# A change to a kernel

A Trainium2 kernel in Tile. Each change is traced through the code before it is run; then its result is given, and at the end why.

## The inputs

From the reference program:

~~~python
D_MODEL = 1024
BATCH = 1
SEQ = 256
DEPTH = 2
HEAD_DIM = 64
N_HEADS_MOBA = 6
N_HEADS_MLA = 4
N_HEADS_FOX = 6
MOBA_BLOCK = 256
MOBA_TOPK = 3
MOBA_Q_BLOCK = 32
Q_BLOCK = 128
MLA_Q_RANK = 256
MLA_KV_RANK = 128
MLA_NOPE_DIM = 64
MLA_ROPE_DIM = 32
MLA_V_DIM = 64
MLA_QK_DIM = MLA_NOPE_DIM + MLA_ROPE_DIM
ROPE_THETA = 10000.0
T5_BUCKETS = 32
T5_MAX_DIST = 1024
D_FF = 2816
CONV_WIDTH = 3
NORM_EPS = 1e-6
NEG_INF = -1e30
W_MOBA = N_HEADS_MOBA * HEAD_DIM
W_MLA = N_HEADS_MLA * MLA_V_DIM
W_FOX = N_HEADS_FOX * HEAD_DIM
MIX_WIDTH = W_MOBA + W_MLA + W_FOX
PROJ_SIZES = (W_MOBA, W_MOBA, W_MOBA, MLA_Q_RANK, MLA_KV_RANK, MLA_ROPE_DIM, W_FOX, W_FOX, W_FOX, N_HEADS_FOX)
PROJ_COLS = sum(PROJ_SIZES)
kernel_name = "hymba_moba_mla_fox_convffn"
_drawn_inputs = setup_inputs
def setup_inputs(seed: int = 0) -> dict:
    key = jax.random.key(seed)
    ks = jax.random.split(key, 20)
    f32 = jnp.float32
    def nrm(k, shape, fan_in):
        return jax.random.normal(k, shape, f32) * (fan_in ** -0.5)
    def gain(k, shape):
        return 1.0 + 0.1 * jax.random.normal(k, shape, f32)
    L = DEPTH
    return {
        "x": jax.random.normal(ks[0], (BATCH, SEQ, D_MODEL), f32),
        "rel_bias": 0.5 * jax.random.normal(ks[1], (T5_BUCKETS, N_HEADS_MOBA), f32),
        "ln_mix_pre": gain(ks[2], (L, D_MODEL)),
        "ln_mix_post": gain(ks[3], (L, D_MODEL)),
        "ln_ffn_pre": gain(ks[4], (L, D_MODEL)),
        "ln_ffn_post": gain(ks[5], (L, D_MODEL)),
        "w_in": nrm(ks[6], (L, D_MODEL, PROJ_COLS), D_MODEL),
        "b_f": 2.0 + 0.5 * jax.random.normal(ks[7], (L, N_HEADS_FOX), f32),
        "q_norm": gain(ks[8], (L, MLA_Q_RANK)),
        "kv_norm": gain(ks[9], (L, MLA_KV_RANK)),
        "w_uq": nrm(ks[10], (L, MLA_Q_RANK, N_HEADS_MLA * MLA_QK_DIM), MLA_Q_RANK),
        "w_ukv": nrm(ks[11], (L, MLA_KV_RANK, N_HEADS_MLA * (MLA_NOPE_DIM + MLA_V_DIM)), MLA_KV_RANK),
        "w_o": nrm(ks[12], (L, MIX_WIDTH, D_MODEL), MIX_WIDTH),
        "w_up": nrm(ks[13], (L, D_MODEL, 2 * D_FF), D_MODEL),
        "conv_w": nrm(ks[14], (L, CONV_WIDTH, 2 * D_FF), CONV_WIDTH),
        "conv_b": 0.01 * jax.random.normal(ks[15], (L, 2 * D_FF), f32),
        "w_down": nrm(ks[16], (L, D_FF, D_MODEL), D_FF),
    }
def setup_inputs(seed=0):
    import zlib
    import numpy as np
    out = dict(_drawn_inputs(seed))
    spreads = {}
    factors = {'conv_b': 4.448}
    for name, (base, spread) in spreads.items():
        noise = np.random.default_rng([zlib.crc32(name.encode()), seed]).standard_normal(out[name].shape)
        drawn = base * np.exp(spread * noise) if base else spread * noise
        out[name] = __import__('jax').numpy.asarray(drawn.astype(out[name].dtype))
    for name, factor in factors.items():
        out[name] = (out[name] * factor).astype(out[name].dtype)
    return out
~~~

## The kernel

This version passes the check below.

~~~python
import math
from contextlib import ExitStack
import numpy as np
import concourse.bass as bass
import concourse.tile as tile
from concourse import mybir
from concourse._compat import with_exitstack
F32 = mybir.dt.float32
F32R = mybir.dt.float32r
AF = mybir.ActivationFunctionType
ALU = mybir.AluOpType
AX = mybir.AxisListType
D = 1024
S = 256
L = 2
HA, HB, HC = 6, 4, 6
PCOLS = 2726
FF = 2816
NJ = FF // 128
EXP_SET, GELU_SET = "natural_log_exp_and_others", "gelu_apprx_tanh_and_others"
NI = NJ // 2
AHEAD = 6
WBUFS = 8
RBUFS = 5
SKEW = 4
EPS = 1e-6
NEG = -1e30
QK = 96
C_U, C_M, C_R = 0, 128, 384
C_W = C_R + 2 * 96
def _consts():
    d = np.zeros((128, 256 + C_W), np.float32)
    c = d[:, 256:]
    p = np.arange(128)
    d[p, p] = 1.0
    c[:, C_U:C_U + 128] = (p[:, None] <= p[None, :])
    d[p, 128 + 127 - p] = 1.0
    j = np.arange(256)
    c[:, C_M:C_M + 256] = np.where(j[None, :] <= p[:, None] + 128, 0.0, NEG)
    inv = (np.float32(10000.0) ** (-np.arange(16, dtype=np.float32) / np.float32(16))).astype(np.float32)
    ang = np.arange(S, dtype=np.float32)[:, None] * inv[None, :]
    cos, sin = np.cos(ang).astype(np.float32), np.sin(ang).astype(np.float32)
    s = np.float32(QK ** -0.5)
    for t in range(2):
        r = slice(t * 128, (t + 1) * 128)
        tab = np.concatenate([cos[r], cos[r], sin[r], cos[r] * s, cos[r] * s, sin[r] * s], axis=1)
        c[:, C_R + t * 96:C_R + (t + 1) * 96] = tab
    n = np.arange(S)
    large = 16 + (np.log(np.maximum(n, 1).astype(np.float32) / np.float32(16))
                  / np.float32(math.log(64)) * np.float32(16)).astype(np.int32)
    bucket = np.where(n < 16, n, np.minimum(large, 31))
    oh = np.zeros((32, 256), np.float32)
    oh[bucket[255 - n], n] = 1.0
    return d, oh
@with_exitstack
def kernel_body(ctx: ExitStack, tc: tile.TileContext, x, rel_bias, ln_mix_pre, ln_mix_post,
                             ln_ffn_pre, ln_ffn_post, w_in, b_f, q_norm, kv_norm, w_uq, w_ukv, w_o,
                             w_up, conv_w, conv_b, w_down, cst_d, oh_d, out):
    nc = tc.nc
    pool = lambda n, b, **k: ctx.enter_context(tc.tile_pool(name=n, bufs=b, **k))
    const = pool("const", 1)
    raw = pool("raw", RBUFS)
    wpool = pool("wpool", WBUFS)
    xtp = pool("xtp", 2)
    q4 = pool("q4", 7)
    lay = pool("lay", 1)
    work = pool("work", 2)
    small = pool("small", 4)
    wk_p = pool("wkp", 8, space=bass.MemoryType.PSUM)
    drm = pool("drm", 1, space=bass.MemoryType.DRAM)
    def wk():
        return wk_p.tile([128, 512], F32, name="wk")
    def acc():
        return [wk(), wk()]
    def t2(shape, dt=F32):
        return work.tile(shape, dt, name="t2", bufs=4)
    def bcast(ap, n):
        return bass.AP(tensor=ap.tensor, offset=ap.offset, ap=[[0, 128], [1, n]])
    def feat_pair():
        xx = xtp.tile([128, 8, 2, S], F32R, name="xx")
        return xx[:, :, 0, :], xx[:, :, 1, :]
    def both(ah, k):
        a = ah[:, k, :]
        p = [list(v) for v in a.ap]
        p[-1][1] = 2 * S
        return bass.AP(tensor=a.tensor, offset=a.offset, ap=p)
    def tok(t):
        return slice(t * 128, t * 128 + 128)
    xt = [const.tile([128, D], F32, name=f"x{t}") for t in range(2)]
    x_v = x.rearrange("b (t p) d -> (b t) p d", p=128)
    cst = const.tile([128, C_W], F32, name="cst")
    ident = const.tile([128, 128], F32, name="ident")
    def gain(ap):
        g = lay.tile([128, D], F32, name="gain", bufs=2)
        nc.sync.dma_start(g, bcast(ap, D))
        return g
    ctx.enter_context(tc.manual_schedule())
    g0 = work.tile([128, D], F32, name="g0", tag="scr", bufs=2)
    nc.gpsimd.memset(g0, 0.0)
    oh = work.tile([32, 256 + HA], F32, name="oh", tag="pr", bufs=4)
    for c in (slice(0, 512), slice(512, 1024)):
        nc.sync.dma_start(xt[0][:, c], x_v[0][:, c])
    nc.scalar.dma_start(ident, cst_d[:, 0:128])
    nc.scalar.dma_start(g0[0:1, :], ln_mix_pre[0:1])
    ones = work.tile([128, 128], F32, name="ones", tag="pr", bufs=4)
    nc.vector.memset(ones, 0.0)
    nc.vector.memset(ones[0:1, :], 1.0)
    warm = t2([128, 512])
    nc.vector.memset(warm, 0.0)
    mhalf = const.tile([128, 1], F32, name="mhalf")
    nc.vector.memset(mhalf, -0.5)
    epsb = const.tile([128, 1], F32, name="epsb")
    nc.vector.memset(epsb, EPS)
    umat = cst[:, C_U:C_U + 128]
    onec = const.tile([128, 1], F32, name="onec")
    nc.vector.memset(onec, 1.0)
    onem = onec.to_broadcast([128, 128])
    mask = cst[:, C_M:C_M + 256]
    wps = wk()
    nc.tensor.matmul(wps, ones, warm, start=True, stop=True)
    gps0 = acc()
    for i in range(2):
        nc.tensor.matmul(gps0[i], ones, g0[:, 512 * i:512 * i + 512], start=True, stop=True)
    def plan():
        for l in range(L):
            wi = w_in[l].rearrange("(k p) c -> p k c", p=128)
            def nat_slabs(nm, c0, n):
                for h in range(4):
                    yield (l, nm, h), (wi[:, 2 * h:2 * h + 2, c0:c0 + n], (2, n))
            def qk_slabs(nm, c0):
                for i in range(6):
                    k = 4 * (i % 2)
                    yield (l, nm, i), (wi[:, k:k + 4, c0 + 256 * (i // 2):c0 + 256 * (i // 2) + 256], (4, 256))
            yield from nat_slabs("c", 1152, 416)
            yield from nat_slabs("v", 768, 384)
            qa_ = list(qk_slabs("qa", 0))
            yield from qa_[:2]
            yield (l, "uq", 0), (w_uq[l].rearrange("(k p) c -> p k c", p=128), (2, 384))
            yield (l, "uk", 0), (w_ukv[l], (512,))
            yield from qa_[2:]
            yield from nat_slabs("f", 2336, 390)
            yield from qk_slabs("qc", 1568)
            wo = w_o[l].rearrange("(k p) c -> k p c", p=128)
            for i in range(8):
                yield (l, "o", i), (wo[i], (1024,))
            wu = w_up[l].rearrange("(k p) c -> p k c", p=128)
            wd = w_down[l].rearrange("(k p) c -> k p c", p=128)
            for i in range(NI + 1):
                if i < 2:
                    for h in range(4):
                        yield (l, "gu", 4 * i + h), ([wu[:, 2 * h:2 * h + 2, c0 + 256 * i:c0 + 256 * i + 256]
                                                      for c0 in (0, FF)], (2, 2, 256))
                elif i < NI:
                    for nm, c0 in (("g", 0), ("u", FF)):
                        for h in range(2):
                            yield (l, nm, 2 * i + h), (wu[:, 4 * h:4 * h + 4, c0 + 256 * i:c0 + 256 * i + 256],
                                                       (4, 256))
                if i:
                    for a in range(2):
                        yield (l, "d", 2 * i - 2 + a), (wd[2 * i - 2 + a], (1024,))
    slabs = list(plan())
    index = {k: i for i, (k, _) in enumerate(slabs)}
    loaded = {}
    nxt = [0]
    staged = []
    nxd = [0]
    done = [0]
    left = [{"d": 4}.get(k[1], 2) for k, _ in slabs]
    hold = [False]
    def shaped(t, shp):
        v = t[:, :int(np.prod(shp))]
        if len(shp) == 3:
            return v.rearrange("p (a g b) -> p a g b", g=shp[1], b=shp[2])
        return v if len(shp) == 1 else v.rearrange("p (a b) -> p a b", b=shp[-1])
    def fetch(upto=10 ** 6, eng=None):
        while nxd[0] < min(nxt[0] + RBUFS, len(slabs), upto):
            _, (src, shp) = slabs[nxd[0]]
            nxd[0] += 1
            st = raw.tile([128, 1024], F32, name="st")
            if len(shp) == 3:
                for g in range(2):
                    nc.sync.dma_start(shaped(st, shp)[:, :, g, :], src[g])
            else:
                (eng or nc.sync).dma_start(shaped(st, shp), src)
            staged.append(st)
    lows = []
    extra = {}
    apart = set()
    def hi_next():
        key, (_, shp) = slabs[nxt[0]]
        nxt[0] += 1
        n = int(np.prod(shp))
        st = staged.pop(0)
        if key in extra:
            h, lo = extra.pop(key)
            apart.add(key)
            done[0] += 1
        else:
            h = wpool.tile([128, 1024], F32R, name="wh")
            lo = wpool.tile([128, 1024], F32R, name="wl")
        nc.scalar.activation(h[:, :n], st[:, :n], AF.Copy)
        lows.append((h, lo, st, n))
        loaded[key] = (shaped(h, shp), shaped(lo, shp))
    def hi_room():
        if nxt[0] < len(slabs) and nxt[0] - done[0] < WBUFS:
            hi_next()
    def lo_next():
        if lows:
            h, lo, st, n = lows.pop(0)
            nc.vector.tensor_tensor(lo[:, :n], st[:, :n], h[:, :n].bitcast(F32), op=ALU.subtract)
    def split_next():
        hi_next()
        lo_next()
    def convert(upto):
        fetch()
        while lows:
            lo_next()
        while nxt[0] <= min(upto, len(slabs) - 1) and nxt[0] - done[0] < WBUFS:
            split_next()
            fetch()
    def slab(key):
        i = index[key]
        convert(i if hold[0] else i + AHEAD)
        assert key in loaded, key
        left[i] -= 1
        done[0] += left[i] == 0 and key not in apart
        return loaded[key]
    def mm3(o, stat, mov, start, stop):
        nc.tensor.matmul(o, stat[0], mov[0], start=start, stop=False)
        nc.tensor.matmul(o, stat[0], mov[1], start=False, stop=False)
        nc.tensor.matmul(o, stat[1], mov[0], start=False, stop=stop)
    def mm3s(o, pairs, start, stop):
        n = len(pairs)
        for i, (stat, mov) in enumerate(pairs):
            nc.tensor.matmul(o, stat[0], mov[0], start=start and i == 0, stop=False)
            nc.tensor.matmul(o, stat[0], mov[1], start=False, stop=False)
        for i, (stat, mov) in enumerate(pairs):
            nc.tensor.matmul(o, stat[1], mov[0], start=False, stop=stop and i == n - 1)
    def split(src, dh, dl):
        nc.scalar.activation(dh, src, AF.Copy)
        nc.vector.tensor_tensor(dl, src, dh.bitcast(F32), op=ALU.subtract)
    def rstd(ms):
        r = small.tile([128, 1], F32, name="r")
        nc.gpsimd.tensor_tensor(r, ms, epsb, op=ALU.add)
        nc.gpsimd.tensor_tensor(r, r, mhalf, op=ALU.pow)
        return r
    HALF = (slice(0, 512), slice(512, 1024))
    def rstd2(src, then=None):
        junk = work.tile([128, 512], mybir.dt.bfloat16, name="junk", bufs=1)
        ms = small.tile([128, 2], F32, name="ms")
        r = small.tile([128, 2], F32, name="r")
        for i in range(2):
            nc.scalar.activation(junk, src[i], AF.Square, scale=1.0 / 32, accum_out=ms[:, i:i + 1])
            if i == 0 and then is not None:
                then()
        def fin():
            nc.gpsimd.tensor_tensor(r[:, 0:1], ms[:, 0:1], epsb, op=ALU.add)
            nc.gpsimd.tensor_tensor(r[:, 1:2], r[:, 0:1], ms[:, 1:2], op=ALU.add)
            nc.gpsimd.tensor_tensor(r[:, 0:1], r[:, 1:2], mhalf, op=ALU.pow)
            return r[:, 0:1]
        return fin
    def scr():
        return work.tile([128, D], F32, name="scr", bufs=2)
    def prenorm(t, g, then=None, mid=None):
        fin = rstd2([xt[t][:, c] for c in HALF], then)
        if mid is not None:
            mid()
        r = fin()
        hn = scr()
        for i in range(2):
            nc.vector.scalar_tensor_tensor(hn[:, HALF[i]], xt[t][:, HALF[i]], r, g[i], op0=ALU.mult, op1=ALU.mult)
        return hn
    def to_feat(t, hn, xh, xl):
        for q in range(2):
            ps = wk().rearrange("p (c f) -> p c f", c=4)
            for c in range(4):
                nc.tensor.transpose(ps[:, c, :], hn[:, (4 * q + c) * 128:(4 * q + c + 1) * 128], ident)
            s = (slice(None), slice(4 * q, 4 * q + 4), tok(t))
            split(ps, xh[s], xl[s])
    def postnorm(t, a, g, dst=None, mid=None):
        fin = rstd2(a)
        y = scr()
        for i in (0, 1):
            nc.vector.tensor_tensor(y[:, HALF[i]], a[i], g[:, HALF[i]], op=ALU.mult)
        if mid is not None:
            mid()
        r = fin()
        for c in HALF:
            nc.vector.scalar_tensor_tensor(xt[t][:, c], y[:, c], r, xt[t][:, c], op0=ALU.mult, op1=ALU.add)
            if dst is not None:
                nc.sync.dma_start(dst[:, c], xt[t][:, c])
    def halves(g):
        return [g[:, c] for c in HALF]
    wbias = const.tile([128, HA, S], F32, name="wbias")
    hk = []
    def bias_loads():
        nc.gpsimd.dma_start(oh[:, :256], oh_d)
        nc.gpsimd.dma_start(oh[:, 256:], rel_bias)
    def bias_start():
        ps = wk()
        nc.tensor.matmul(ps[:HA, :256], oh[:, 256:], oh[:, :256], start=True, stop=True)
        rr = work.tile([HA, 384], F32, name="rr", tag="pr", bufs=4)
        nc.vector.memset(rr[:, 256:], NEG)
        nc.vector.tensor_copy(rr[:, :256], ps[:HA, :256])
        sd = drm.tile([HA, 384], F32, name="sd")
        nc.gpsimd.dma_start(sd, rr)
        jm = work.tile([128, 128], F32, name="jm", tag="pr", bufs=4)
        nc.gpsimd.dma_start(jm, cst_d[:, 128:256])
        hk.append(xtp.tile([128, HA, S], F32, name="hk", tag="xx"))
        nc.gpsimd.dma_start(hk[0], bass.AP(tensor=sd.tensor, offset=sd.offset, ap=[[1, 128], [384, HA], [1, S]]))
        hk.append(jm)
    def bias_end():
        for i in range(3):
            ps = wk()
            nc.tensor.matmul(ps, hk[1], hk[0][:, 2 * i:2 * i + 2, :].rearrange("p a b -> p (a b)"),
                             start=True, stop=True)
            nc.scalar.activation(wbias[:, 2 * i:2 * i + 2, :].rearrange("p a b -> p (a b)"), ps, AF.Copy)
    act_set = nc.scalar.preload_act_table_set
    out_v = out.rearrange("b (t p) d -> (b t) p d", p=128)
    identr = const.tile([6, 6], F32R, name="identr")
    hn_next = [None, None]
    for l in range(L):
        if l == 0:
            lc = lay.tile([128, 390], F32, name="lc")
            xh, xl = feat_pair()
        else:
            xh, xl = nx
        vs = [q4.tile([128, 1024], F32, name="q4") for _ in range(2)]
        qs = [q4.tile([128, 4, S], F32, name="q4") for _ in range(2)]
        def vtile(kind, t, h):
            if kind == "a":
                return vs[0][:, t * 384 + h * 64:t * 384 + h * 64 + 64]
            if kind == "c":
                return vs[1][:, t * 384 + h * 64:t * 384 + h * 64 + 64]
            return vs[t][:, 768 + h * 64:768 + h * 64 + 64]
        def feat(i):
            return qs[i // 4][:, i % 4, :]
        def nat_piece(ps, nm, t, n, h):
            wh, wl = slab((l, nm, h))
            mm3s(ps[:, :n], [((xh[:, 2 * h + k, tok(t)], xl[:, 2 * h + k, tok(t)]), (wh[:, k, :], wl[:, k, :]))
                             for k in range(2)], h == 0, h == 3)
        def nat(nm, t, n):
            ps = wk()
            for h in range(4):
                nat_piece(ps, nm, t, n, h)
            return ps
        cT_ = lay.tile([128, 2, 3, S], F32R, name="cT", tag="b6")
        cT = [cT_[:, 0], cT_[:, 1]]
        kr = lay.tile([128, 2, 32], F32, name="kr")
        sp = lay.tile([128, 2, 6], F32, name="sp")
        def rope(dst, src, tab, nh):
            cs = tab[:, None, 0:32].to_broadcast([128, nh, 32])
            sn = tab[:, None, 32:48].to_broadcast([128, nh, 16])
            a = work.tile([128, 2, HB, 32], F32, name="rp", tag="junk", bufs=1)[:, :, :nh, :]
            nc.vector.tensor_tensor(a[:, 1, :, 0:16], src[:, :, 16:32], sn, op=ALU.mult)
            nc.vector.tensor_tensor(a[:, 1, :, 16:32], src[:, :, 0:16], sn, op=ALU.mult)
            nc.vector.tensor_tensor(a[:, 0], src, cs, op=ALU.mult)
            nc.vector.tensor_tensor(dst[:, :, 0:16], a[:, 0, :, 0:16], a[:, 1, :, 0:16], op=ALU.subtract)
            nc.vector.tensor_tensor(dst[:, :, 16:32], a[:, 0, :, 16:32], a[:, 1, :, 16:32], op=ALU.add)
        def c_norm(t, ps):
            sq = t2([128, 384])
            cn = t2([128, 384])
            for o, n in ((0, 256), (256, 128)):
                ms = small.tile([128, 1], F32, name="ms")
                nc.scalar.activation(sq[:, o:o + n], ps[:, o:o + n], AF.Square, scale=n ** -0.5, accum_out=ms)
                r = rstd(ms)
                nc.vector.scalar_tensor_tensor(cn[:, o:o + n], ps[:, o:o + n], r, lc[:, o:o + n],
                                               op0=ALU.mult, op1=ALU.mult)
            rope(kr[:, t:t + 1, :], ps[:, None, 384:416], cst[:, C_R + 96 * t:C_R + 96 * t + 48], 1)
            return cn
        def c_feat(t, cn):
            pt = wk()
            for c in range(3):
                nc.tensor.transpose(pt[:, c * 128:c * 128 + 128], cn[:, c * 128:c * 128 + 128], ident)
            split(pt[:, :384].rearrange("p (c f) -> p c f", c=3), cT[0][:, :, tok(t)], cT[1][:, :, tok(t)])
        def f_end(t, ps):
            z = small.tile([128, 6], F32, name="z")
            nc.vector.tensor_tensor(z, ps[:, 384:390], lc[:, 384:390], op=ALU.add)
            nc.scalar.activation(vs[1][:, t * 384:t * 384 + 384], ps[:, :384], AF.Copy)
            az = small.tile([128, 6], F32, name="az")
            nc.vector.scalar_tensor_tensor(az, z, -1.0, z, op0=ALU.mult, op1=ALU.max)
            e = small.tile([128, 6], F32, name="e")
            nc.scalar.activation(e, az, AF.Exp, scale=-1.0)
            u = small.tile([128, 6], F32, name="u")
            nc.vector.tensor_scalar(u, e, 1.0, None, op0=ALU.add)
            lg = small.tile([128, 6], F32, name="lg")
            nc.scalar.activation(lg, u, AF.Ln)
            nc.vector.scalar_tensor_tensor(e, u, -1.0, e, op0=ALU.add, op1=ALU.subtract)
            nc.vector.tensor_tensor(lg, lg, e, op=ALU.subtract)
            nc.vector.tensor_scalar(z, z, -1.0, 0.0, op0=ALU.mult, op1=ALU.max)
            nc.vector.tensor_tensor(sp[:, t, :], z, lg, op=ALU.add)
        def proj(o, nm, i, a, k0, ah, al):
            wh, wl = slab((l, nm, 2 * i + k0 // 4))
            c = slice(a * 128, a * 128 + 128)
            mm3s(o, [((wh[:, k % 4, c], wl[:, k % 4, c]), (ah[:, k, :], al[:, k, :])) for k in range(k0, k0 + 4)],
                 k0 == 0, k0 == 4)
        def qk_end(i, ps, base):
            for a in range(2):
                f = 2 * i + a
                nc.scalar.activation(feat(base + f), ps[:, a, :], AF.Copy, scale=0.125 if f < 3 else 1.0)
        def qk_group(nm, i, base):
            ps = wk().rearrange("p (a b) -> p a b", a=2)
            for a in range(2):
                for k0 in (0, 4):
                    proj(ps[:, a, :], nm, i, a, k0, xh, xl)
            qk_end(i, ps, base)
        qbk = []
        qk_nat = {}
        def mla_up(t):
            uqh, uql = slab((l, "uq", 0))
            ukh, ukl = slab((l, "uk", 0))
            s_ = float(np.float32(QK ** -0.5))
            ps = wk()
            for k in range(2):
                mm3(ps[:, :384], (cT[0][:, k, tok(t)], cT[1][:, k, tok(t)]), (uqh[:, k, :], uql[:, k, :]),
                    k == 0, k == 1)
            pq = ps[:, :384].rearrange("p (h e) -> p h e", e=QK)
            qn = t2([128, HB, QK])
            nc.scalar.activation(qn[:, :, :64], pq[:, :, :64], AF.Copy, scale=s_)
            rope(qn[:, :, 64:], pq[:, :, 64:], cst[:, C_R + 96 * t + 48:C_R + 96 * t + 96], HB)
            pk_ = wk()
            mm3(pk_, (cT[0][:, 2, tok(t)], cT[1][:, 2, tok(t)]), (ukh, ukl), True, True)
            pk = pk_.rearrange("p (h e) -> p h e", e=128)
            kn = t2([128, HB, QK])
            nc.scalar.activation(kn[:, :, :64], pk[:, :, :64], AF.Copy)
            nc.vector.tensor_copy(kn[:, :, 64:], kr[:, t:t + 1, :].to_broadcast([128, HB, 32]))
            nc.scalar.activation(vs[t][:, 768:].rearrange("p (h e) -> p h e", e=64), pk[:, :, 64:], AF.Copy)
            qk_nat[t] = (qn, kn)
        def mla_feat(t):
            for src, dst in zip(qk_nat[t], qbk):
                pt = wk()
                for h in range(HB):
                    nc.tensor.transpose(pt[:QK, h * 128:h * 128 + 128], src[:, h, :], ident)
                nc.scalar.activation(dst[:QK, :, tok(t)], pt[:QK].rearrange("p (h q) -> p h q", h=HB), AF.Copy)
        nb = []
        fx = {}
        def fox_sum():
            gps = wk()
            nc.tensor.matmul(gps[:6, 16:144], sp[:, 0, :], umat, start=True, stop=True)
            nc.tensor.matmul(gps[:6, 144:272], sp[:, 0, :], onem, start=True, stop=False)
            nc.tensor.matmul(gps[:6, 144:272], sp[:, 1, :], umat, start=False, stop=True)
            nc.tensor.matmul(gps[:, 0:6], umat, sp[:, 0, :], start=True, stop=True)
            nc.tensor.matmul(gps[:, 6:12], onem, sp[:, 0, :], start=True, stop=False)
            nc.tensor.matmul(gps[:, 6:12], umat, sp[:, 1, :], start=False, stop=True)
            gr = t2([6, 2, S], F32R)
            split(gps[:6, 16:272], gr[:, 0, :], gr[:, 1, :])
            g = lay.tile([128, 12], F32, name="g")
            nc.vector.tensor_copy(g, gps[:, :12])
            fx["g"], fx["gr"] = g, gr
            nb.extend(lay.tile([128, HC, 128 * (t + 1)], F32, name=f"nb{t}", tag=("b3", "b6")[t]) for t in range(2))
        def fox_bias(i):
            g, gr = fx["g"], fx["gr"]
            ps = wk().rearrange("p (a b) -> p a b", a=2)
            for a in range(2):
                sel = identr[:, 2 * i + a:2 * i + a + 1].to_broadcast([6, 128])
                nc.tensor.matmul(ps[:, a, :], sel, gr[:, 0, :], start=True, stop=False)
                nc.tensor.matmul(ps[:, a, :], sel, gr[:, 1, :], start=False, stop=True)
            for a in range(2):
                h = 2 * i + a
                for t in range(2):
                    n = 128 * (t + 1)
                    nc.vector.scalar_tensor_tensor(nb[t][:, h, :], ps[:, a, :n], g[:, 6 * t + h:6 * t + h + 1],
                                                   mask[:, 256 - n:], op0=ALU.subtract, op1=ALU.add)
        def pair_qk(hds):
            scs = [wk() for _ in hds]
            for t in range(2):
                for (q, k, _, _, _), sc in zip(hds, scs):
                    if t == 0:
                        nc.tensor.matmul(sc[:, :128], q[:, :128], k[:, :128], start=True, stop=True)
                    else:
                        nc.tensor.matmul(sc[:, 128:384], q[:, 128:], k, start=True, stop=True)
            return scs
        RG = (slice(0, 128), slice(128, 384))
        def softmax_exp(hds, scs):
            res = []
            for hd, sc in zip(hds, scs):
                nm = small.tile([128, 2], F32, name="nm")
                sm = small.tile([128, 2], F32, name="sm")
                pr = work.tile([128, 384], F32, name="pr", bufs=4)
                for t in range(2):
                    nc.vector.tensor_tensor_reduce(out=pr[:, RG[t]], in0=sc[:, RG[t]], in1=hd[2][t], scale=-1.0,
                                                   scalar=3.0e38, op0=ALU.add, op1=ALU.min,
                                                   accum_out=nm[:, t:t + 1])
                    nc.scalar.activation(pr[:, RG[t]], pr[:, RG[t]], AF.Exp, scale=-1.0,
                                         bias=nm[:, t:t + 1], accum_out=sm[:, t:t + 1])
                res.append((pr, sm))
            return res
        def softmax_div(res):
            for pr, sm in res:
                ri = small.tile([128, 2], F32, name="ri")
                nc.vector.reciprocal(ri, sm)
                for t in range(2):
                    nc.vector.tensor_scalar(pr[:, RG[t]], pr[:, RG[t]], ri[:, t:t + 1], None, op0=ALU.mult)
            return [pr for pr, _ in res]
        def pair_t(prs):
            out = []
            for pr in prs:
                pT = wk()
                for kb in range(3):
                    nc.tensor.transpose(pT[:, kb * 128:kb * 128 + 128], pr[:, kb * 128:kb * 128 + 128], ident)
                pS = work.tile([128, 384], F32, name="pS", bufs=2)
                nc.scalar.activation(pS, pT[:, :384], AF.Copy)
                out.append(pS)
            return out
        def pair_pv(hds, pSs, o):
            for (_, _, _, v, r), pS in zip(hds, pSs):
                nc.tensor.matmul(o[r, :], v[0], pS[:, :256], start=True, stop=False)
            for (_, _, _, v, r), pS in zip(hds, pSs):
                nc.tensor.matmul(o[r, 128:], v[1], pS[:, 256:], start=False, stop=True)
        def heads():
            for h in range(HA):
                r = slice(64 * (h % 2), 64 * (h % 2) + 64)
                yield (lambda h=h, r=r: (feat(h // 2)[r], feat(3 + h // 2)[r], [wbias[:, h, 128:], wbias[:, h, :]],
                                         [vtile("a", t, h) for t in range(2)], r))
            for h in range(HB):
                r = slice(64 * (h % 2), 64 * (h % 2) + 64)
                yield (lambda h=h, r=r: (qbk[0][:QK, h, :], qbk[1][:QK, h, :], [mask[:, 128:], mask],
                                         [vtile("b", t, h) for t in range(2)], r))
            for h in range(HC):
                r = slice(64 * (h % 2), 64 * (h % 2) + 64)
                yield (lambda h=h, r=r: (feat(6 + h // 2)[r], feat(9 + h // 2)[r], [nb[0][:, h, :], nb[1][:, h, :]],
                                         [vtile("c", t, h) for t in range(2)], r))
        def small_loads(l):
            nc.sync.dma_start(lc[:, :256], bcast(q_norm[l], 256))
            nc.sync.dma_start(lc[:, 256:384], bcast(kv_norm[l], 128))
            nc.sync.dma_start(lc[:, 384:390], bcast(b_f[l], 6))
        if l == 0:
            act_set(EXP_SET)
            fetch(1)
            hn = [prenorm(0, gps0, lambda: [nc.scalar.dma_start(xt[1][:, c], x_v[1][:, c]) for c in HALF]), None]
            fetch(2, nc.scalar)
            split_next()
            fetch(4, nc.scalar)
            to_feat(0, hn[0], xh, xl)
        else:
            hn = hn_next
        cps = [wk(), wk()]
        vps = [wk(), wk()]
        def c_piece(t, h):
            nat_piece(cps[t], "c", t, 416, h)
        def v_piece(t, h):
            nat_piece(vps[t], "v", t, 384, h)
        def v_end(t):
            nc.scalar.activation(vs[0][:, 384 * t:384 * t + 384], vps[t][:, :384], AF.Copy)
        if l == 0:
            hold[0] = True
            c_piece(0, 0)
            split_next()
            c_piece(0, 1)
            hn[1] = prenorm(1, gps0)
            split_next()
            bias_loads()
            to_feat(1, hn[1], xh, xl)
            small_loads(0)
            nc.sync.dma_start(cst[:, C_R:], cst_d[:, 256 + C_R:])
            hold[0] = False
            for t, h in ((1, 0), (1, 1), (0, 2), (1, 2), (0, 3), (1, 3)):
                c_piece(t, h)
            nc.vector.tensor_copy(identr, ident[:6, :6])
            cn = [c_norm(t, cps[t]) for t in range(2)]
            bias_start()
            for h in range(4):
                for t in range(2):
                    v_piece(t, h)
            nc.sync.dma_start(cst[:, :C_R], cst_d[:, 256:256 + C_R])
            v_end(0)
            v_end(1)
            c_feat(0, cn[0])
            c_feat(1, cn[1])
        else:
            hold[0] = False
            c_piece(0, 0)
            c_piece(0, 1)
            c_piece(0, 2)
            c_piece(0, 3)
            cn0 = c_norm(0, cps[0])
            for h in range(3):
                v_piece(0, h)
            to_feat(1, hn[1], xh, xl)
            v_piece(0, 3)
            v_end(0)
            for h in range(4):
                c_piece(1, h)
            cn1 = c_norm(1, cps[1])
            c_feat(0, cn0)
            for h in range(4):
                v_piece(1, h)
            v_end(1)
            c_feat(1, cn1)
        qk_group("qa", 0, 0)
        mla_up(0)
        mla_up(1)
        qk_group("qa", 1, 0)
        g_post = gain(ln_mix_post[l])
        qbk.extend(q4.tile([128, 4, S], F32, name="q4") for _ in range(2))
        qs.append(q4.tile([128, 4, S], F32, name="q4"))
        mla_feat(0)
        if l == 0:
            bias_end()
        mh, ml = feat_pair()
        fill = []
        def f_fill(t):
            st = {}
            def piece(h):
                if h == 0:
                    st["ps"] = wk()
                nat_piece(st["ps"], "f", t, 390, h)
                if h == 3:
                    f_end(t, st["ps"])
            return [(1.0, lambda h=h: piece(h)) for h in range(4)]
        def q_fill(nm, i, base):
            st = {}
            def piece(a, k0):
                if a == 0 and k0 == 0:
                    st["ps"] = wk().rearrange("p (a b) -> p a b", a=2)
                proj(st["ps"][:, a, :], nm, i, a, k0, xh, xl)
                if a == 1 and k0 == 4:
                    qk_end(i, st["ps"], base)
            return [(1.44, lambda a=a, k0=k0: piece(a, k0)) for a in range(2) for k0 in (0, 4)]
        fill += q_fill("qa", 2, 0) + [(1.05, lambda: mla_feat(1))] + f_fill(0) + f_fill(1) + q_fill("qc", 0, 6) + [(1.0, fox_sum)]
        q2 = q_fill("qc", 1, 6)
        for i in range(3):
            fill += [q2[i]] + [q2[3]] * (i == 2) + [(0.5, lambda i=i: fox_bias(i))]
        wacc = {}
        def wo_piece(t, k):
            if t not in wacc:
                wacc[t] = acc()
            a = wacc[t]
            wh, wl = slab((l, "o", k))
            for n in range(2):
                c = slice(n * 512, n * 512 + 512)
                mm3(a[n], (mh[:, k, tok(t)], ml[:, k, tok(t)]), (wh[:, c], wl[:, c]), k == 0, k == 7)
        def pump(us):
            while fill and us > fill[0][0] / 2:
                c, f = fill.pop(0)
                f()
                us -= c
            return us
        hl = list(heads())
        hd, pr, pS = {}, {}, {}
        def step(n, per, ahead=0.5):
            m = n - 1
            hd[n] = [hl[2 * n](), hl[2 * n + 1]()]
            sc = pair_qk(hd[n])
            if m >= 0:
                pS[m] = pair_t(pr[m])
            e = softmax_exp(hd[n], sc)
            had = pump(min(1.45, per))
            pr[n] = softmax_div(e)
            had = pump(per * ahead - 1.45 + had)
            if m >= 0:
                values(m)
            pump(per * (1 - ahead) + had)
        def values(m):
            o = wk()[:, :256]
            pair_pv(hd[m], pS[m], o)
            split(o, mh[:, m, :], ml[:, m, :])
        step(0, 6.9)
        total = sum(c for c, _ in fill)
        for n in range(1, 5):
            step(n, total / 4)
        pump(1e9)
        g_fpre = gain(ln_ffn_pre[l])
        fill += q_fill("qc", 2, 6)
        step(5, 6.0, 1.0)
        pump(1e9)
        for n, wo in ((6, ((0, 0), (0, 1), (0, 2))), (7, ((0, 3), (0, 4)))):
            fill += [(1.4, lambda t=t, k=k: wo_piece(t, k)) for t, k in wo]
            step(n, 1.4 * len(wo))
            pump(1e9)
        act_set(GELU_SET)
        wo_piece(1, 0)
        pS[7] = pair_t(pr[7])
        wo_piece(0, 5)
        wo_piece(0, 6)
        values(7)
        wo_piece(1, 1)
        wo_piece(0, 7)
        hold[0] = True
        for k in (2, 3):
            wo_piece(1, k)
        lo_next()
        postnorm(0, wacc[0], g_post, mid=hi_next)
        lo_next()
        hn0 = prenorm(0, halves(g_fpre), mid=hi_next)
        for k in (4, 5, 6):
            wo_piece(1, k)
        fh, fl = feat_pair()
        to_feat(0, hn0, fh, fl)
        wo_piece(1, 7)
        lo_next()
        fetch()
        hi_next()
        def three():
            hi_next()
            lo_next()
            hi_next()
        postnorm(1, wacc[1], g_post, mid=three)
        lo_next()
        lo_next()
        fetch()
        hn1 = prenorm(1, halves(g_fpre), mid=hi_next)
        lo_next()
        hold[0] = False
        ct = t2([88, 2, 128])
        cw = conv_w[l].rearrange("k (j p) -> (k j) p", p=128)
        nc.sync.dma_start(ct[:, 0, :], cw[0:88])
        nc.sync.dma_start(ct[:44, 1, :], cw[88:132])
        nc.sync.dma_start(ct[44:88, 1, :], conv_b[l].rearrange("(j p) -> j p", p=128))
        cv = lay.tile([128, 176], F32, name="cv")
        def conv_prep():
            ps = wk()
            nc.tensor.transpose(ps[:, 0:88], ct[:, 0, :], ident[:88, :88])
            nc.tensor.transpose(ps[:, 88:176], ct[:, 1, :], ident[:88, :88])
            nc.vector.tensor_copy(cv, ps[:, :176])
        def up_nat(i, t, mid=None):
            ps = wk()
            for h in range(4):
                if mid is not None and h == 3:
                    mid()
                wh, wl = [w.rearrange("p k g c -> p k (g c)") for w in slab((l, "gu", 4 * i + h))]
                mm3s(ps, [((fh[:, 2 * h + k, tok(t)], fl[:, 2 * h + k, tok(t)]), (wh[:, k, :], wl[:, k, :]))
                          for k in range(2)], h == 0, h == 3)
            nc.scalar.activation(un[t][:, i, :], ps, AF.Copy)
        def up_feat(i, us):
            for a in range(2):
                for t in range(2):
                    for g in range(2):
                        nc.tensor.transpose(us[a][:, g, tok(t)], un[t][:, i, 256 * g + 128 * a:256 * g + 128 * a + 128],
                                            ident)
            conv_glu(i, us)
        def up(i, us, parts, mid=None):
            for n, (g, a) in enumerate(parts):
                if mid is not None and n == 2:
                    mid()
                ps = wk()
                c = slice(a * 128, a * 128 + 128)
                for k0 in (0, 4):
                    wh, wl = slab((l, "gu"[g], 2 * i + k0 // 4))
                    for k in range(k0, k0 + 4):
                        nc.tensor.matmul(ps, wh[:, k % 4, c], both(fh, k), start=k == 0, stop=False)
                    for k in range(k0, k0 + 4):
                        nc.tensor.matmul(ps[:, :S], wl[:, k % 4, c], fh[:, k, :], start=False, stop=k == 7)
                if a not in us:
                    us[a] = t2([128, 2, S])
                nc.scalar.activation(us[a][:, g, :], ps[:, S:], AF.Copy)
                nc.vector.tensor_tensor(us[a][:, g, :], ps[:, :S], us[a][:, g, :], op=ALU.add)
        def conv_glu(i, us, parts=(0, 1), mid=None):
            if i not in hs:
                hp = q4.tile([128, 2, 2, S], F32R, name="hp", tag="q4")
                hs[i] = [(hp[:, a, 0, :], hp[:, a, 1, :]) for a in range(2)]
            ys, ges = {}, {}
            for a in parts:
                j = 2 * i + a
                y = t2([128, 2, S])
                for g in range(2):
                    cj = 22 * g + j
                    nc.scalar.activation(y[:, g, :], us[a][:, g, :], AF.Identity, scale=cv[:, 88 + cj:89 + cj],
                                         bias=cv[:, 132 + cj:133 + cj])
                ys[a] = y
            if mid is not None:
                mid()
            for a in parts:
                j = 2 * i + a
                y, u = ys[a], us[a]
                for g in range(2):
                    cj = 22 * g + j
                    nc.vector.scalar_tensor_tensor(y[:, g, 1:], u[:, g, :S - 1], cv[:, 44 + cj:45 + cj],
                                                   y[:, g, 1:], op0=ALU.mult, op1=ALU.add)
                    nc.vector.scalar_tensor_tensor(y[:, g, 2:], u[:, g, :S - 2], cv[:, cj:cj + 1],
                                                   y[:, g, 2:], op0=ALU.mult, op1=ALU.add)
                ge = work.tile([128, S], F32, name="ge", tag="pr", bufs=4)
                nc.scalar.activation(ge, y[:, 0, :], AF.Gelu_apprx_tanh)
                ges[a] = ge
            for a in parts:
                hv = work.tile([128, S], F32, name="hv", tag="pr", bufs=4)
                nc.vector.tensor_tensor(hv, ges[a], ys[a][:, 1, :], op=ALU.mult)
                split(hv, *hs[i][a])
        ac = []
        hs = {}
        def down(i, t, ns=(0, 1)):
            for n in ns:
                c = slice(n * 512, n * 512 + 512)
                for a in range(2):
                    j = 2 * i + a
                    wh, wl = slab((l, "d", j))
                    mm3(ac[t][n], (hs[i][a][0][:, tok(t)], hs[i][a][1][:, tok(t)]), (wh[:, c], wl[:, c]),
                        j == 0, j == NJ - 1)
        un = [q4.tile([128, 2, 512], F32, name="un", tag="q4") for _ in range(2)]
        def feat_us():
            return [wk().rearrange("p (a b) -> p a b", a=2) for _ in range(2)]
        up_nat(0, 0)
        up_nat(1, 0, mid=lambda: to_feat(1, hn1, fh, fl))
        up_nat(0, 1)
        conv_prep()
        up_nat(1, 1)
        up_feat(0, feat_us())
        late = []
        last = l == L - 1
        for i in range(2, NI):
            us = {}
            if i < NI - 1:
                up(i, us, ((0, 0), (0, 1), (1, 0), (1, 1)), (lambda: up_feat(1, feat_us())) if i == 2 else None)
                conv_glu(i, us)
            else:
                up(i, us, ((0, 0), (1, 0)))
                conv_glu(i, us, (0,))
                hold[0] = True
                up(i, us, ((0, 1), (1, 1)))
                conv_glu(i, us, (1,), hi_next)
                hi_next()
                lo_next()
                lo_next()
                if not last:
                    act_set(EXP_SET)
            if i == 2:
                ac.extend(acc() for _ in range(2))
            if i == 6:
                ex = xtp.tile([128, 8, 2, S], F32R, name="xx").rearrange("p a b c -> p (a b c)")
                for j in range(2):
                    extra[(l, "d", 2 * (NI - SKEW) + j)] = [ex[:, 2048 * j + 1024 * n:2048 * j + 1024 * n + 1024]
                                                            for n in range(2)]
                if not last:
                    lc = lay.tile([128, 390], F32, name="lc")
                    small_loads(l + 1)
            if i == 4:
                g_fpost = gain(ln_ffn_post[l])
            if i == 5 and not last:
                g_pre = gain(ln_mix_pre[l + 1])
            for j in ((0, 1) if i == 2 else (i - 1,)):
                down(j, 0)
                if j >= NI - SKEW:
                    late.append(j)
                else:
                    down(j, 1)
        down(late.pop(0), 1)
        down(NI - 1, 0)
        late.append(NI - 1)
        down(late.pop(0), 1)
        fetch()
        def room2():
            hi_room()
            hi_room()
        postnorm(0, ac[0], g_fpost, out_v[0] if last else None, mid=room2)
        lo_next()
        lo_next()
        if not last:
            fetch()
            hn_next[0] = prenorm(0, halves(g_pre), mid=room2)
            lo_next()
        for n in range(2):
            for j in late:
                if n and j == NI - 1 and not last:
                    xh, xl = feat_pair()
                    to_feat(0, hn_next[0], xh, xl)
                    nx = [xh, xl]
                    lo_next()
                down(j, 1, (n,))
        fetch()
        room2()
        postnorm(1, ac[1], g_fpost, out_v[1] if last else None, mid=lo_next)
        if not last:
            lo_next()
            fetch()
            room2()
            hn_next[1] = prenorm(1, halves(g_pre), mid=lo_next)
            lo_next()
_INS = ['x', 'rel_bias', 'ln_mix_pre', 'ln_mix_post', 'ln_ffn_pre', 'ln_ffn_post', 'w_in', 'b_f', 'q_norm',
        'kv_norm', 'w_uq', 'w_ukv', 'w_o', 'w_up', 'conv_w', 'conv_b', 'w_down']
_OUTS = [((1, 256, 1024), 'float32')]
def kernel(**inputs):
    import concourse.bacc as _bacc
    import concourse.tile as _tile
    from concourse.bass_utils import run_bass_kernel_spmd as _run
    nc = _bacc.Bacc("TRN2", target_bir_lowering=False, num_devices=1)
    arrays, args = {}, []
    cst, oh = _consts()
    data = {n: inputs[n] for n in _INS}
    data["cst"], data["oh"] = cst, oh
    for name, a in data.items():
        a = np.ascontiguousarray(np.asarray(a))
        arrays[f"in_{name}_dram"] = a
        args.append(nc.dram_tensor(f"in_{name}_dram", a.shape, mybir.dt.from_np(a.dtype), kind="ExternalInput").ap())
    for i, (shape, dtype) in enumerate(_OUTS):
        args.append(nc.dram_tensor(f"out_{i}_dram", shape, mybir.dt.from_np(np.dtype(dtype)),
                                   kind="ExternalOutput").ap())
    with _tile.TileContext(nc) as tc:
        kernel_body(tc, *args)
    r = _run(nc, [arrays], core_ids=[0])
    return r.results[0]["out_0_dram"]
~~~

## The check

Each version is built for the chip and then run in the instruction-level simulator with its race detector on. The run must end, and the outputs must be finite and agree with the reference within bounds. A version can fail by a data race, a semaphore race, a deadlock, NaN or inf, wrong values, a read of memory that it has not written, or a refusal by the build. The simulator fills memory that was never written with NaN and refuses most reads of bytes that still belong to an earlier tile. Tile gives a tile its slot at its first write; tiles of one tag take their slots in the order in which the code first writes them, while other ready work may be reordered; a deadlock over slots is found when the kernel is built. The race detector takes semaphore waits and drains, with what follows from them, as order. Queue order serves between TensorE's matmuls and transposes, except in the row-tile case below; on another engine it does not order a compute instruction's write after an earlier compute instruction's read, whatever the distance. It also counts as data races, when nothing orders them, two engines on one PSUM bank and 32-partition quadrant, reads included; two matmuls from different row tiles of one tiling mode into one bank and quadrant; and two Pool instructions in which different Q7 cores both read or both write the same 16 partitions, the cores being counted from each operand's start partition. A wait on an engine's compute instruction covers its earlier compute instructions. Most reads of SBUF or PSUM bytes last written under another tensor's name are refused, padding included.

## Change 1, to the kernel above

~~~diff
--- before.py
+++ after.py
@@ -29,12 +29,11 @@
 C_U, C_M, C_R = 0, 128, 384
 C_W = C_R + 2 * 96
 def _consts():
-    d = np.zeros((128, 256 + C_W), np.float32)
-    c = d[:, 256:]
+    d = np.zeros((128, 128 + C_W), np.float32)
+    c = d[:, 128:]
     p = np.arange(128)
     d[p, p] = 1.0
     c[:, C_U:C_U + 128] = (p[:, None] <= p[None, :])
-    d[p, 128 + 127 - p] = 1.0
     j = np.arange(256)
     c[:, C_M:C_M + 256] = np.where(j[None, :] <= p[:, None] + 128, 0.0, NEG)
     inv = (np.float32(10000.0) ** (-np.arange(16, dtype=np.float32) / np.float32(16))).astype(np.float32)
@@ -50,7 +49,7 @@
                   / np.float32(math.log(64)) * np.float32(16)).astype(np.int32)
     bucket = np.where(n < 16, n, np.minimum(large, 31))
     oh = np.zeros((32, 256), np.float32)
-    oh[bucket[255 - n], n] = 1.0
+    oh[bucket[n], n] = 1.0
     return d, oh
 @with_exitstack
 def kernel_body(ctx: ExitStack, tc: tile.TileContext, x, rel_bias, ln_mix_pre, ln_mix_post,
@@ -292,7 +291,10 @@
     def halves(g):
         return [g[:, c] for c in HALF]
     wbias = const.tile([128, HA, S], F32, name="wbias")
-    hk = []
+    def rev(a):
+        p = [list(x) for x in a.ap]
+        p[-1][0] = -p[-1][0]
+        return bass.AP(tensor=a.tensor, offset=a.offset + p[-1][1] - 1, ap=p)
     def bias_loads():
         nc.gpsimd.dma_start(oh[:, :256], oh_d)
         nc.gpsimd.dma_start(oh[:, 256:], rel_bias)
@@ -300,24 +302,14 @@
         ps = wk()
         nc.tensor.matmul(ps[:HA, :256], oh[:, 256:], oh[:, :256], start=True, stop=True)
         rr = work.tile([HA, 384], F32, name="rr", tag="pr", bufs=4)
-        nc.vector.memset(rr[:, 256:], NEG)
-        nc.vector.tensor_copy(rr[:, :256], ps[:HA, :256])
+        nc.vector.memset(rr[:, :127], NEG)
+        nc.vector.memset(rr[:, 383:], NEG)
+        nc.vector.tensor_copy(rr[:, 127:383], ps[:HA, :256])
         sd = drm.tile([HA, 384], F32, name="sd")
         nc.gpsimd.dma_start(sd, rr)
-        jm = work.tile([128, 128], F32, name="jm", tag="pr", bufs=4)
-        nc.gpsimd.dma_start(jm, cst_d[:, 128:256])
-        hk.append(xtp.tile([128, HA, S], F32, name="hk", tag="xx"))
-        nc.gpsimd.dma_start(hk[0], bass.AP(tensor=sd.tensor, offset=sd.offset, ap=[[1, 128], [384, HA], [1, S]]))
-        hk.append(jm)
-    def bias_end():
-        for i in range(3):
-            ps = wk()
-            nc.tensor.matmul(ps, hk[1], hk[0][:, 2 * i:2 * i + 2, :].rearrange("p a b -> p (a b)"),
-                             start=True, stop=True)
-            nc.scalar.activation(wbias[:, 2 * i:2 * i + 2, :].rearrange("p a b -> p (a b)"), ps, AF.Copy)
+        nc.gpsimd.dma_start(wbias, bass.AP(tensor=sd.tensor, offset=sd.offset, ap=[[1, 128], [384, HA], [1, S]]))
     act_set = nc.scalar.preload_act_table_set
     out_v = out.rearrange("b (t p) d -> (b t) p d", p=128)
-    identr = const.tile([6, 6], F32R, name="identr")
     hn_next = [None, None]
     for l in range(L):
         if l == 0:
@@ -442,24 +434,21 @@
             nc.tensor.matmul(gps[:, 0:6], umat, sp[:, 0, :], start=True, stop=True)
             nc.tensor.matmul(gps[:, 6:12], onem, sp[:, 0, :], start=True, stop=False)
             nc.tensor.matmul(gps[:, 6:12], umat, sp[:, 1, :], start=False, stop=True)
-            gr = t2([6, 2, S], F32R)
-            split(gps[:6, 16:272], gr[:, 0, :], gr[:, 1, :])
+            gr = t2([6, S])
+            nc.scalar.activation(gr, gps[:6, 16:272], AF.Copy)
             g = lay.tile([128, 12], F32, name="g")
             nc.vector.tensor_copy(g, gps[:, :12])
-            fx["g"], fx["gr"] = g, gr
+            fx["g"] = g
             nb.extend(lay.tile([128, HC, 128 * (t + 1)], F32, name=f"nb{t}", tag=("b3", "b6")[t]) for t in range(2))
+            gd = drm.tile([6, S], F32, name=f"gd{l}")
+            nc.gpsimd.dma_start(gd, gr)
+            nc.gpsimd.dma_start(nb[1], bass.AP(tensor=gd.tensor, offset=gd.offset, ap=[[0, 128], [S, 6], [1, S]]))
         def fox_bias(i):
-            g, gr = fx["g"], fx["gr"]
-            ps = wk().rearrange("p (a b) -> p a b", a=2)
-            for a in range(2):
-                sel = identr[:, 2 * i + a:2 * i + a + 1].to_broadcast([6, 128])
-                nc.tensor.matmul(ps[:, a, :], sel, gr[:, 0, :], start=True, stop=False)
-                nc.tensor.matmul(ps[:, a, :], sel, gr[:, 1, :], start=False, stop=True)
-            for a in range(2):
-                h = 2 * i + a
+            g = fx["g"]
+            for h in (2 * i, 2 * i + 1):
                 for t in range(2):
                     n = 128 * (t + 1)
-                    nc.vector.scalar_tensor_tensor(nb[t][:, h, :], ps[:, a, :n], g[:, 6 * t + h:6 * t + h + 1],
+                    nc.vector.scalar_tensor_tensor(nb[t][:, h, :], nb[1][:, h, :n], g[:, 6 * t + h:6 * t + h + 1],
                                                    mask[:, 256 - n:], op0=ALU.subtract, op1=ALU.add)
         def pair_qk(hds):
             scs = [wk() for _ in hds]
@@ -510,7 +499,7 @@
         def heads():
             for h in range(HA):
                 r = slice(64 * (h % 2), 64 * (h % 2) + 64)
-                yield (lambda h=h, r=r: (feat(h // 2)[r], feat(3 + h // 2)[r], [wbias[:, h, 128:], wbias[:, h, :]],
+                yield (lambda h=h, r=r: (feat(h // 2)[r], feat(3 + h // 2)[r], [rev(wbias[:, h, :128]), rev(wbias[:, h, :])],
                                          [vtile("a", t, h) for t in range(2)], r))
             for h in range(HB):
                 r = slice(64 * (h % 2), 64 * (h % 2) + 64)
@@ -552,17 +541,16 @@
             bias_loads()
             to_feat(1, hn[1], xh, xl)
             small_loads(0)
-            nc.sync.dma_start(cst[:, C_R:], cst_d[:, 256 + C_R:])
+            nc.sync.dma_start(cst[:, C_R:], cst_d[:, 128 + C_R:])
             hold[0] = False
             for t, h in ((1, 0), (1, 1), (0, 2), (1, 2), (0, 3), (1, 3)):
                 c_piece(t, h)
-            nc.vector.tensor_copy(identr, ident[:6, :6])
             cn = [c_norm(t, cps[t]) for t in range(2)]
             bias_start()
             for h in range(4):
                 for t in range(2):
                     v_piece(t, h)
-            nc.sync.dma_start(cst[:, :C_R], cst_d[:, 256:256 + C_R])
+            nc.sync.dma_start(cst[:, :C_R], cst_d[:, 128:128 + C_R])
             v_end(0)
             v_end(1)
             c_feat(0, cn[0])
@@ -595,8 +583,6 @@
         qbk.extend(q4.tile([128, 4, S], F32, name="q4") for _ in range(2))
         qs.append(q4.tile([128, 4, S], F32, name="q4"))
         mla_feat(0)
-        if l == 0:
-            bias_end()
         mh, ml = feat_pair()
         fill = []
         def f_fill(t):
@@ -617,10 +603,11 @@
                 if a == 1 and k0 == 4:
                     qk_end(i, st["ps"], base)
             return [(1.44, lambda a=a, k0=k0: piece(a, k0)) for a in range(2) for k0 in (0, 4)]
-        fill += q_fill("qa", 2, 0) + [(1.05, lambda: mla_feat(1))] + f_fill(0) + f_fill(1) + q_fill("qc", 0, 6) + [(1.0, fox_sum)]
-        q2 = q_fill("qc", 1, 6)
+        fill += q_fill("qa", 2, 0) + [(1.05, lambda: mla_feat(1))] + f_fill(0) + f_fill(1)
+        q0, q1, q2 = [q_fill("qc", i, 6) for i in range(3)]
+        fill += q0[:2] + [(1.0, fox_sum)] + q0[2:] + q1
         for i in range(3):
-            fill += [q2[i]] + [q2[3]] * (i == 2) + [(0.5, lambda i=i: fox_bias(i))]
+            fill += [(0.0, lambda i=i: fox_bias(i))] + q2[i:i + 1] * (i < 2)
         wacc = {}
         def wo_piece(t, k):
             if t not in wacc:
@@ -661,23 +648,23 @@
             step(n, total / 4)
         pump(1e9)
         g_fpre = gain(ln_ffn_pre[l])
-        fill += q_fill("qc", 2, 6)
-        step(5, 6.0, 1.0)
+        fill += q2[2:] + [(1.4, lambda: wo_piece(0, 0))]
+        step(5, 4.3, 1.0)
         pump(1e9)
-        for n, wo in ((6, ((0, 0), (0, 1), (0, 2))), (7, ((0, 3), (0, 4)))):
+        for n, wo in ((6, ((0, 1), (0, 2), (0, 3))), (7, ((0, 4), (0, 5)))):
             fill += [(1.4, lambda t=t, k=k: wo_piece(t, k)) for t, k in wo]
             step(n, 1.4 * len(wo))
             pump(1e9)
         act_set(GELU_SET)
         wo_piece(1, 0)
         pS[7] = pair_t(pr[7])
-        wo_piece(0, 5)
+        wo_piece(1, 1)
         wo_piece(0, 6)
         values(7)
-        wo_piece(1, 1)
+        wo_piece(1, 2)
         wo_piece(0, 7)
         hold[0] = True
-        for k in (2, 3):
+        for k in (3,):
             wo_piece(1, k)
         lo_next()
         postnorm(0, wacc[0], g_post, mid=hi_next)
~~~

### Trace

1. The hunks in order.
- `_consts`: the constant array narrows to 128 + 576 = 704 columns, the reversal matrix goes, and the one-hot is indexed by `bucket[n]`.
- `rev` is new. `bias_start` fills `rr` at 127..382 with NEG around it and loads `wbias` by DMA. `bias_end`, `hk`, `jm` and `identr` go.
- `fox_sum`: `gr` becomes [6, 256] F32 and goes through DRAM tile `gd{l}` into `nb[1]` (tag b6). `fox_bias` works from `nb[1]`.
- `heads` reads `wbias` through `rev`.
- The `cst` loads shift by 128 columns and the `bias_end` call goes.
- The fill list is reordered: `q0[:2]`, `fox_sum`, `q0[2:]`, `q1`, then biases with `q2[0]`, `q2[1]`.
- Steps 5 to 7 and the tail move `wo_piece` calls, which touches the slab counters, wpool (8 `wh`, 8 `wl`) and PSUM tag `wk`.

2. Constants. `c = d[:, 128:]`, with loads from `128 + C_R` and `128:128 + C_R`. The identity stays at columns 0..127 and `ident` loads those. All offsets agree.

3. Bias arithmetic. `rr[127+n]` holds the bias of distance n, and `wbias[p,h,j] = rr[h,p+j]`. Reversed over 256, key k reads j = 255-k, distance p+128-k. Over `:128`, j = 127-k gives distance p-k. Negative distances fall in 0..126, which is NEG. The largest index is 127+255 = 382, and memset, copy and memset cover 0..383. Values are right.

4. Is `rev` a legal operand? The last pair becomes [-1, n] and the offset moves by n-1, so it stays inside the row and dim 0 is untouched. The Trainium skill, in its VectorE perf mode text, accepts step -1 even for a fast mode. How the builder tracks a negative step is not printed.

5. Fox path. The DMA from `gd` has pattern `[[0,128],[S,6],[1,S]]`, filling all 6×256 of `nb[1]`. Names `gd0` and `gd1` are separate tags. Tag b6 held `cT_`, last read in `mla_up(1)`, earlier than the fill list. In `fox_bias`, t=0 reads `nb[1][:,h,:128]` before t=1 rewrites that row in place with identical in and out patterns. The G value is the same as before, without the split. ScalarE and VectorE both read bank `gps` with no data link; Tile orders same-bank pairs on one tile, so that closes.

6. Fill order. Step 0: pump(1.45) runs one piece, pump(2.01) one, pump(4.02) two and `mla_feat(1)`, so feats 4 and 5 exist before n=1. `pump(1e9)` empties the list before step 5, whose heads need feats 6 and 9 (groups 0 and 1). Group 2 ends inside step 5, before n=6 uses feat 10. Good.

7. PSUM. Step 5 holds the `q2` bank, 2 scores and 2 transposes: 5. Step 6 holds 2 accumulators + 2 + 2 + 1 = 7. The tail holds 4 accumulators + 2 + 1 = 7. This fits in 8.

8. Attention output order. `wo_piece(0,5)` in step 7 needs `values(5)`, issued in step 6. `wo_piece(0,6)` needs `values(6)`, from step 7. k=0 comes first and k=7 last for both t. Values stay right.

9. Do the slab counters still match the unconditional `hi_next` calls? Count relative to slab o0: N = `nxt`, Dn = `done`. All earlier slabs are finished, as every `qc` slab has had two uses.
Passing code: after `wo_piece(0,4)`, N=8, Dn=0. `(1,0)` gives Dn=1. `(0,5)`: convert(11), 8-1=7<8, N=9. `(0,6)`: 9-1=8, nothing. `(1,1)`: Dn=2. `(0,7)`: N=10. With hold, `(1,2)` and `(1,3)`: Dn=4. In use: 6.
New code: `(0,0)` N=7, `(0,1)` N=8; through `(0,5)`, N=8 and Dn=0. `(1,0)`: Dn=1. `(1,1)`: convert(7) does nothing, Dn=2. `(0,6)`: convert(12), N=9 then N=10. `(1,2)`: convert(8) nothing, Dn=3. `(0,7)`: 10-3=7<8, N=11. With hold, `(1,3)`: Dn=4. In use: 7, one more than before.

10. Follow both through the norms. `postnorm(0, ..., mid=hi_next)` and `prenorm(0, ..., mid=hi_next)` each add one without testing WBUFS. Passing: 12-4=8. New: 13-4=9. The ninth `wh` must wait for o4, freed by `wo_piece(1,4)`. That matmul needs only `mh`, `ml` and loaded o4, so PE reaches it without ScalarE's later work. This first overrun is a stall, not a cycle.

11. Next, `(1,4)` to `(1,7)` make Dn=8. Then come one `hi_next`, two in `three`, and one in `prenorm(1, ..., mid=hi_next)`. Passing: N=16, 16-8=8, exactly gu0..gu7 in eight slots. New: N=17, 17-8=9. Index 16 in `plan()` is `d` 0, since gu0..gu3 and gu4..gu7 are indices 8..15 and `d` follows at i=1. Staging is sufficient: the `fetch()` calls keep `staged` filled, so no pop fails.

12. Who can free a `wh` slot for d0? All eight belong to gu0..gu7. gu0..gu3 are read by `up_nat(0,0)` and `up_nat(0,1)`; gu4..gu7 by `up_nat(1,0)` and `up_nat(1,1)`. So the first release needs `up_nat(0,1)`, whose stationary operand is `fh[:, ..., tok(1)]`. That is written by `to_feat(1, hn1, fh, fl)`, called as `mid` of `up_nat(1,0)`, through `split`: `nc.scalar.activation(dh, src, AF.Copy)`. This activation is later in ScalarE's order than d0's `nc.scalar.activation(h[:, :n], st[:, :n], AF.Copy)`.
The cycle: d0's conversion waits for a gu slot, that waits for `up_nat(0,1)`, that waits for the tok(1) split, and that sits behind d0's conversion. The skill's PSUM page calls ScalarE's queue strict FIFO, and `tc.manual_schedule()` is entered, so the written engine order should hold. Could the scheduler move the split forward? The body of `manual_schedule` is not printed; that is the one escape.

13. Does layer 1 differ? The same counters apply, but layer 0 meets the cycle first.

14. Weighing. The bias and fox rewrites are sound in value; the negative-step read is a smaller risk. The reordered output pieces let `convert` take one more slab before `hold[0] = True`, and the fixed `hi_next` calls then ask for a ninth weight tile while eight are pinned. In written order that is a certain cycle, expected to be found over slots at build. The forecast is a deadlock.

Verdict before the run: it deadlocks (chance of passing: 12 in 100).

### Result

The version deadlocked.

~~~text
DeadlockException: Deadlock detected!
Tile wh_1643 (needed by I-1645, InstActivation from kernel.py::200) is waiting for a slot of tag 'wh' (without tag= or offset=, a tile's tag is its name) of pool 'wpool' (bufs=8); all of that tag's slots are held by wh_1480, wh_1487, wh_1513, wh_1540, wh_1554, wh_1607, wh_1618, wh_1622.
Tile st_1661 (needed by I-1662, InstDMACopy from kernel.py::183) is waiting for a slot of tag 'st' (without tag= or offset=, a tile's tag is its name) of pool 'raw' (bufs=5); all of that tag's slots are held by st_1563, st_1565, st_1632, st_1634, st_1636.
If the tiles on a line above must be live at the same time, raise bufs= for their tag or give some of them another tag.
  line 874, in kernel: with _tile.TileContext(nc) as tc:
~~~

## Trying a fix

Steps 9 to 12 found it: `wh_1643`, written by activation I-1645, is the ninth tile, d0, against the eight `wh` slots; `st_1661` likely queues behind it. A repair must enter the norms with N=10, so `hold[0] = True` belongs before `wo_piece(0, 7)`, which took the extra slab.

~~~diff
--- before.py
+++ after.py
@@ -663,6 +663,6 @@
         values(7)
         wo_piece(1, 2)
+        hold[0] = True
         wo_piece(0, 7)
-        hold[0] = True
         for k in (3,):
             wo_piece(1, k)
~~~

Under hold, `wo_piece(0, 7)` calls `convert(7)`, which takes nothing. N stays 10 and `wo_piece(1, 3)` makes Dn=4, the passing kernel's counts with `lows` empty and five slabs staged. The fixed `hi_next` calls then end at 16-8=8, gu0..gu7, in both layers. All o slabs are loaded already. What remains is a fault the deadlock hid, chiefly how the tools treat the negative step in `rev`; values and PSUM totals recount sound. Chance of passing: 84 in 100.

The patched version passed the check.

The pass confirms that the patch cures the deadlock, and shows no fault behind it; the patched version was not run on a chip. All of the change stays except the early conversion of one slab. "A repair must enter the norms with N=10" is too strong: N=11 with one later `hi_next` fewer, for instance in `prenorm(1, ...)`, also ends at 16 - 8 = 8.

## Why change 1 failed

The deciding rule is the check's: a tile takes its slot at its first write, and `wpool` has `WBUFS = 8` for each tag. `convert` and `hi_room` test `nxt[0] - done[0] < WBUFS`, but `hi_next` does not. Before the change only the order of the `wo_piece` calls and the place of `hold[0] = True` among them protected it: they left two slots spare at `postnorm(0, ...)`, so the fixed conversions ended exactly at eight.

On a chip. The build stops while the instructions are being ordered, so no program exists and nothing reaches a chip.

The trace in hindsight. The forecast was right by the right cause. Steps 9 to 12 decided it, chiefly step 11's "New: N=17, 17-8=9".

Step 7 is false in "Step 5 holds the `q2` bank, 2 scores and 2 transposes: 5". The new step 5 also runs `wo_piece(0,0)`: pump(2.86) runs `q2[3]` and leaves 1.42, above 0.7. Its two accumulators make seven banks, and the output bank of `values(4)`, which the count also left out, makes eight tiles in all, still within the eight slots. The try's "PSUM totals recount sound" holds for the limit but not for that total of 5.

Step 12 left `tc.manual_schedule()` open; the result settles that no reordering rescued the split. Step 4's doubt about tracking a negative step is answered, for the check, by the patched version, which keeps `rev` and passed.

To carry over. When work that frees weight slabs is reordered ahead of unconditional prefetches, recount taken minus done at each call that skips the room test. If it exceeds the slots, check whether the release depends on work queued behind the waiting conversion.
